# A change to a kernel

A Trainium2 kernel in Tile. Each change is traced through the code before it is run; then its result is given, and at the end why.

## The inputs

From the reference program:

~~~python
D_MODEL = 1024
BATCH = 1
SEQ = 256
DEPTH = 1
RET_WIDTH = D_MODEL
RET_HEADS = 8
RET_HEAD_DIM = RET_WIDTH // RET_HEADS
RET_CHUNK = 128
ROPE_BASE = 10000.0
LRU_WIDTH = D_MODEL
LRU_BLOCKS = 8
LRU_BLOCK_DIM = LRU_WIDTH // LRU_BLOCKS
LRU_C = 8.0
CONV_WIDTH = 4
MIX_WIDTH = RET_WIDTH + LRU_WIDTH
IN_SPLITS = (RET_WIDTH, 2 * RET_WIDTH, 3 * RET_WIDTH, 4 * RET_WIDTH, 4 * RET_WIDTH + LRU_WIDTH)
IN_WIDTH = 4 * RET_WIDTH + 2 * LRU_WIDTH
NORM_EPS = 1e-6
DEPTH_2 = 2
CTX_LEN = 256
GRID_W = 64
N_BRANCH = 3
BRANCH_W = D_MODEL // 2
HEAD_DIM = 64
ML_HEADS = 4
ML_HEAD_DIM = BRANCH_W // ML_HEADS
ML_CHUNK = 64
GQA_HEADS = BRANCH_W // HEAD_DIM
GQA_KV_HEADS = 2
GQA_GROUP = GQA_HEADS // GQA_KV_HEADS
NA_HEADS = BRANCH_W // HEAD_DIM
NA_WIN_R = 8
NA_WIN_C = 16
Q_BLOCK = 128
ROPE_THETA = 10000.0
FFN_DIM = ((8 * D_MODEL // 3 + 127) // 128) * 128
CONV_K = 3
EPS = 1e-6
IN_SPLITS_2 = tuple(sum(IN_SIZES[:i + 1]) for i in range(len(IN_SIZES) - 1))
def setup_inputs(seed=0):
    out = dict(first_inputs(seed))
    for name, value in second_inputs(seed + 1).items():
        if name != "x":
            out[name + "_2"] = value
    return out
def setup_inputs(seed=0):
    import zlib
    import numpy as np
    out = dict(_drawn_inputs(seed))
    spreads = {}
    factors = {'conv_b': 2.829,
     'gate_a_b': 34.225,
     'gate_x_b': 23.445,
     'g_post_ffn_2': 2.762,
     'g_ml_out_2': 3.097,
     'g_q_2': 8.0,
     'g_k_2': 8.0,
     'na_rpb_2': 25.557,
     'conv_b_2': 5.458}
    for name, (base, spread) in spreads.items():
        noise = np.random.default_rng([zlib.crc32(name.encode()), seed]).standard_normal(out[name].shape)
        drawn = base * np.exp(spread * noise) if base else spread * noise
        out[name] = jnp.asarray(drawn.astype(out[name].dtype))
    for name, factor in factors.items():
        out[name] = (out[name] * factor).astype(out[name].dtype)
    return out
~~~

## The kernel

This version passes the check below. Parts that the changes do not touch are left out, as marked.

~~~python
import math
from contextlib import ExitStack
import concourse.bass as bass
import concourse.tile as tile
# ... lines 5 to 10 stand in the diff
PSUM = bass.MemoryType.PSUM
DRAM = bass.MemoryType.DRAM
P = 128
T = 256
D = 1024
KT = 8
# ... lines 17 to 22 stand in the diff
    PARAMS[name] = (NPARAM, n)
    NPARAM += n
_param("norm_in_g", 8)
# ... lines 26 to 41 left out
class Kern:
    def __init__(self, tc, A, es):
        self.tc, self.nc, self.A, self.es = tc, tc.nc, A, es
        self.n = 0
        self.cp = es.enter_context(tc.tile_pool(name="const", bufs=1))
        self.wp = es.enter_context(tc.tile_pool(name="weights", bufs=3))
        self.ps = es.enter_context(tc.tile_pool(name="psum", bufs=2, space=PSUM))
        self.dp = es.enter_context(tc.tile_pool(name="dram", bufs=1, space=DRAM))
# ... lines 50 to 52 left out
    def bank(self, tag, bufs):
        return self.ps.tile([P, 512], F32, name=self.nm("ps" + tag), tag="ps" + tag, bufs=bufs)
    def tl(self, pool, shape, tag, bufs=1, dt=F32):
        return pool.tile(shape, dt, name=self.nm(tag), tag=tag, bufs=bufs)
    def param(self, name):
        o, n = PARAMS[name]
        return self.prm[:, o : o + n]
    def weights(self, src):
        nc = self.nc
# ... lines 62 to 75 stand in the diff
        mm(ps, a[0], b[1], start=False, stop=False)
        mm(ps, a[1], b[0], start=False, stop=last)
    def gemm_feat(self, w, x, c0, c1, kts=KT, off=0):
        hi, lo = w
        ps = self.bank("g", 3)[:, : c1 - c0]
        for kt in range(kts):
            k = slice(off + kt * P, off + (kt + 1) * P)
            self.mm3(ps, (hi[:, k], lo[:, k]), x(kt, slice(c0, c1)), kt == 0, kt == kts - 1)
        return ps
    def gemm_tok(self, src, x, seqs, cols=(0, 256), order=None):
        c0, c1 = cols
        n = c1 - c0
        pss = {s: self.bank("g", 3)[:, : 2 * n].rearrange("p (t c) -> p t c", t=2) for s in seqs}
        nk = src.shape[-1] // 256
        order = order or list(range(0, nk, 4))
        done = 0
        for k0 in order:
            hi, lo = self.weights(src[:, k0 * 256 : min(nk, k0 + 4) * 256])
            hi = hi.rearrange("p (k c) -> p k c", c=256)
            lo = lo.rearrange("p (k c) -> p k c", c=256)
            m = hi.shape[1]
            for s in seqs:
                for t in range(2):
                    for j in range(m):
                        r = slice(s * T + t * P, s * T + (t + 1) * P)
# ... lines 101 to 129 stand in the diff
                for t in range(2):
                    kt = 2 * kp + j
                    nc.tensor.transpose(pt[:, j * T + t * P : j * T + (t + 1) * P], ys[t][:, kt * P : (kt + 1) * P], self.idn)
            for j in range(2):
                kt = 2 * kp + j
                src = pt[:, j * T : (j + 1) * T]
                g = gain[:, kt : kt + 1]
                h = hi[:, kt, c0 : c0 + T]
                l = lo[:, kt, c0 : c0 + T]
                if shift is None:
                    nc.scalar.activation(h, src, AF.Copy, scale=g)
# ... lines 141 to 164 stand in the diff
        nc.gpsimd.dma_start(out=self.mlmask, in_=A["ml_mask"])
        self.modT = [self.cp.tile([P, 48, 2], F32, name=f"modT{l}") for l in range(2)]
        self.cv = self.cp.tile([P, KT, 32], F32, name="cv")
# ... lines 168 to 202 stand in the diff
            for r in range(2):
                nc.vector.scalar_tensor_tensor(sc[:, i, r], mt[:, 24 * i + 8 : 24 * i + 16, r], 1.0, self.param(f"{g0}{l}"), ALU.add, ALU.mult)
                nc.vector.tensor_tensor(gg[:, i, r], mt[:, 24 * i + 16 : 24 * i + 24, r], self.param(f"{g1}{l}"), ALU.mult)
        pt = self.bank("t", 2)
        nc.tensor.transpose(pt[:32, :P], gg.rearrange("p i r k -> p (i r k)"), self.idn)
# ... lines 208 to 214 stand in the diff
    def first_block(self):
# ... lines 216 to 227 stand in the diff
            dec = cst[:, 2 * T :].rearrange("p (h c) -> p h c", h=KT)
            gw = self.tl(pa, [P, 16, P], "gw")
            nc.gpsimd.dma_start(out=gw[:, 0:8], in_=A["gate_a_w"].rearrange("n i o -> i n o"))
            nc.gpsimd.dma_start(out=gw[:, 8:16], in_=A["gate_x_w"].rearrange("n i o -> i n o"))
            gob = self.tl(pa, [P, D], "gob")
# ... lines 233 to 240 stand in the diff
            nc.scalar.activation(sp, sp, AF.Exp, scale=-1.0)
# ... lines 242 to 248 stand in the diff
            qT = self.tl(pa, [P, KT, T], "qT")
            kT = self.tl(pa, [P, KT, T], "kT")
# ... lines 251 to 253 left out
            cb = self.param("conv_b")
            def xn(kt, r):
# ... lines 256 to 261 stand in the diff
                nc.scalar.activation(xc, ps, AF.Identity, scale=cw[:, 3, n : n + 1], bias=cb[:, n : n + 1])
                for j in (1, 2, 3):
                    nc.vector.scalar_tensor_tensor(xc[:, j:], ps[:, : T - j], cw[:, 3 - j, n : n + 1], xc[:, j:], ALU.mult, ALU.add)
                pg = self.bank("s", 2)
# ... lines 266 to 310 stand in the diff
                nc.tensor.matmul(s[:, T:384], kT[:, h, P:T], qT[:, h, P:T], start=True, stop=True)
                pT = self.tl(pa, [P, 384], "pT", 2)
# ... lines 313 to 318 left out
                bs = self.tl(pa, [P, 2, 6], "bs", 2)
                mv = self.tl(pa, [P, 2, 2], "mv", 2)
                for t in range(2):
# ... lines 322 to 328 stand in the diff
                pt = self.bank("t", 2)
                for t in range(2):
# ... lines 331 to 348 stand in the diff
        (eng or self.nc.sync).dma_start(out=t, in_=src)
        return t
    def row(self, pool, tag, src, n, bufs=1):
        return self.load(pool, [P, n], tag, src.broadcast_to([P, n]), bufs)
    def new_h(self):
        hh = self.tl(self.hp, [P, KT, 512], "hh", 1, F32R)
        hl = self.tl(self.hp, [P, KT, 512], "hl", 1, F32R)
        self.hh, self.hl = hh, hl
        self.h = lambda kt, r: (hh[:, kt, r], hl[:, kt, r])
    def pre_norm(self, x, pool, l, i, s, xs=None):
        self.norm_to_feat(x, pool, self.hh, self.hl, s * T, self.sc[l][:, i, s], self.shift(l, i, s), xs)
    def softmax_pv(self, pool, units, vs, keys, ps_out, evac):
# ... lines 361 to 363 left out
        for j, unit in enumerate(units):
# ... lines 365 to 384 left out
            pTs.append(pT)
        for k in range(nk):
# ... lines 387 to 394 stand in the diff
            gp = es.enter_context(self.tc.tile_pool(name=f"gqa{l}", bufs=1))
            gq, gk = (self.row(gp, n, A["rows"][l : l + 1, o : o + 64], 64) for n, o in (("gq", 512), ("gk", 576)))
# ... lines 397 to 412 left out
            def heads(ps, nh, s, g, tab, scale):
# ... lines 414 to 416 left out
                sq = self.tl(gp, [P, 512], "sq", 1)
# ... lines 418 to 424 stand in the diff
                        v3(qn)[:, tt * nh : (tt + 1) * nh], pv[:, tt], ss[:, tt * nh : (tt + 1) * nh].unsqueeze(2).broadcast_to([P, nh, 64]), ALU.mult
# ... lines 426 to 459 left out
            for g in range(2):
                pss = self.gemm_tok(A[f"w_aq{l}"][g], self.h, qs)
                for s in qs:
# ... lines 463 to 466 left out
                    for hp in range(2):
                        pt = self.bank("t", 2)
                        for j in range(2):
                            for tt in range(2):
                                nc.tensor.transpose(
                                    pt[:, j * T + tt * P : j * T + (tt + 1) * P],
                                    st[:, tt * 4 + 2 * hp + j].bitcast(F32).rearrange("p c f -> p (c f)"),
                                    self.idn,
# ... lines 475 to 480 stand in the diff
                    kv = pr // 2
                    def unit(qt, j):
                        ps = self.bank("s", 2)
                        for i, ss in enumerate(ks):
# ... lines 485 to 510 stand in the diff
                    W = 8 * 7 * P
                    for qt in range(2):
                        for rr in range(2):
                            r = 2 * qt + rr
# ... lines 515 to 520 stand in the diff
                pq = self.gemm_feat(self.weights(A[f"w_nqk{l}"][pr]), self.h, 0, nq)
# ... lines 522 to 529 left out
                kk = []
                for j in range(2):
# ... lines 532 to 542 stand in the diff
                    def unit(qt, j):
                        ps = self.bank("s", 2)
                        for c in range(2):
                            nc.tensor.matmul(ps[:, :n], q[j][:, s * T + qt * P : s * T + (qt + 1) * P], kk[j][c][:, ks], start=c == 0, stop=c == 1)
                        if s == 0:
# ... lines 548 to 569 stand in the diff
            nc.scalar.activation(u, gz[64:128], AF.Abs, bias=gb[64:128])
            nc.vector.tensor_scalar(lf, gz[64:128], gb[64:128], 0.0, ALU.add, ALU.min)
# ... lines 572 to 595 left out
            for g in range(2):
                pss = self.gemm_tok(A[f"w_mv{l}"][g], self.h, (0, 1))
                for s in (0, 1):
                    for t in range(2):
# ... lines 600 to 606 stand in the diff
                    if t is None:
                        t = self.tl(mp, [P, 512], "ub", 4)
# ... lines 609 to 616 left out
                k = self.tl(mp, [P, 512], "mk", 2)
                ps = self.gemm_feat(self.weights(A[f"w_mqk{l}"][h]), self.h, 0, nq)
# ... lines 619 to 624 stand in the diff
                    cs = slice(tj * P, (tj + 1) * P)
                    s = self.bank("s", 2)
# ... lines 627 to 643 left out
                    nc.vector.reciprocal(den, den)
# ... lines 645 to 664 stand in the diff
                        nc.vector.scalar_tensor_tensor(v, v, ss[:, 4 * t + h : 4 * t + h + 1], gs[s][:, t, h * P : (h + 1) * P], ALU.mult, ALU.mult)
                for hp in range(2):
                    pt = self.bank("t", 2)
# ... lines 668 to 670 left out
                    for j in range(2):
                        h = 2 * hp + j
# ... lines 673 to 690 stand in the diff
        nc, A, tc = self.nc, self.A, self.tc
        nq = len(qs) * T
        src = [self.xd[0], A["ctx"][0] if l == 0 else self.xd[1]]
# ... lines 694 to 741 stand in the diff
            cb = self.param(f"conv_b_2{l}")
            mid = []
            with ExitStack() as es2:
                tp = es2.enter_context(tc.tile_pool(name=f"ffnt{l}", bufs=1))
                for i in range(22):
                    ag = []
                    for n in (i, 22 + i):
# ... lines 749 to 753 left out
                        nc.vector.scalar_tensor_tensor(u3[:, :, 1:], p3[:, :, : T - 1], cw[:, 0, n : n + 1], u3[:, :, 1:], ALU.mult, ALU.add)
# ... lines 755 to 777 stand in the diff
        self.new_h()
# ... lines 779 to 784 left out
        self.layer(1, (0,), out)
# ... lines 786 to 798 stand in the diff
    return np.ascontiguousarray(w.reshape(k // P, P, n // P, P).transpose(2, 1, 0, 3)).reshape(n // P, P, -1)
# ... lines 800 to 805 left out
    I = {k: np.asarray(v) for k, v in inputs.items()}
    A = {"x": I["x"], "ident": np.eye(P, dtype=f32)}
# ... lines 808 to 860 left out
        A[n] = I[n]
# ... lines 862 to 884 left out
~~~

## The check

Each version is built for the chip and then run in the instruction-level simulator with its race detector on. The run must end, and the outputs must be finite and agree with the reference within bounds. A version can fail by a data race, a semaphore race, a deadlock, NaN or inf, wrong values, a read of memory that it has not written, or a refusal by the build. The simulator fills memory that was never written with NaN and refuses most reads of bytes that still belong to an earlier tile. Tile gives a tile its slot at its first write; tiles of one tag take their slots in the order in which the code first writes them, while other ready work may be reordered; a deadlock over slots is found when the kernel is built.

## Change 1, to the kernel above

~~~diff
--- before.py
+++ after.py
@@ -5,6 +5,7 @@
 from concourse import mybir
 F32 = mybir.dt.float32
 F32R = mybir.dt.float32r
+I32 = mybir.dt.int32
 AF = mybir.ActivationFunctionType
 ALU = mybir.AluOpType
 AX = mybir.AxisListType
@@ -17,6 +18,7 @@
 EPS = 1e-6
 HEAD_SCALE = 64**-0.5
 PARAMS = {}
+FILLS = [[(1, 1, 2), 1, (2, 1, 1)], [(3, 0, 2), 1, (3, 0, 1)]]
 NPARAM = 0
 def _param(name, n):
     global NPARAM
@@ -62,14 +64,19 @@
         n = src.shape[-1]
         raw = self.tl(self.wp, [P, 1024], "wr", 4)[:, :n]
         nc.sync.dma_start(out=raw, in_=src)
-        hi = self.tl(self.wp, [P, 1024], "wh", 3, F32R)[:, :n]
-        lo = self.tl(self.wp, [P, 1024], "wl", 3, F32R)[:, :n]
+        hi = self.tl(self.wp, [P, 1024], "wh", 4, F32R)[:, :n]
+        lo = self.tl(self.wp, [P, 1024], "wl", 4, F32R)[:, :n]
         nc.scalar.copy(hi, raw)
         nc.vector.tensor_tensor(lo, raw, hi.bitcast(F32), ALU.subtract)
         return hi, lo
-    def split(self, hi, lo, src):
-        self.nc.scalar.copy(hi, src)
-        self.nc.vector.tensor_tensor(lo, src, hi.bitcast(F32), ALU.subtract)
+    def split(self, hi, lo, src, scale=None):
+        nc = self.nc
+        if scale is None:
+            nc.scalar.copy(hi, src)
+            nc.vector.tensor_tensor(lo, src, hi.bitcast(F32), ALU.subtract)
+        else:
+            nc.scalar.activation(hi, src, AF.Copy, scale=scale)
+            nc.vector.scalar_tensor_tensor(lo, src, scale, hi.bitcast(F32), ALU.mult, ALU.subtract)
     def mm3(self, ps, a, b, first, last):
         mm = self.nc.tensor.matmul
         mm(ps, a[0], b[0], start=first, stop=False)
@@ -101,29 +108,33 @@
                         self.mm3(pss[s][:, t], x(k0 + j, r), (hi[:, j, c0:c1], lo[:, j, c0:c1]), done + j + t == 0, done + j + 1 == nk and t == 1)
             done += m
         return pss
-    def rstd(self, out, ss, n):
-        self.nc.scalar.activation(out, ss, AF.Ln, scale=1.0 / n, bias=self.eps)
-        self.nc.scalar.activation(out, out, AF.Exp, scale=-0.5)
-    def mean_sq(self, pool, x):
+    def fill(self, n):
+        for _ in range(n):
+            i = next((i for i, (ready, _) in enumerate(self.fillers) if ready()), None)
+            if i is None:
+                return
+            self.fillers.pop(i)[1]()
+    def rstd(self, pool, out, ss, n):
         nc = self.nc
-        n = x.shape[-1] // 512
-        bs = self.tl(pool, [P, n, 6], "nbs", 2)
-        for i in range(n):
-            nc.vector.bn_stats(bs[:, i], x[:, i * 512 : (i + 1) * 512])
-        mv = self.tl(pool, [P, 2], "nmv", 2)
-        nc.vector.bn_aggr(mv, bs)
-        ms = self.tl(pool, [P, 1], "nms", 4)
-        nc.vector.scalar_tensor_tensor(ms, mv[:, 0:1], mv[:, 0:1], mv[:, 1:2], ALU.mult, ALU.add)
-        return ms
+        k = ss.shape[-1]
+        v, w, t = (self.tl(pool, [P, 8], f"rstd{i}", 2)[:, :k] for i in range(3))
+        nc.vector.tensor_scalar(v, ss, 1.0 / n, EPS, ALU.mult, ALU.add)
+        nc.vector.tensor_scalar(t.bitcast(I32), v.bitcast(I32), 1, None, ALU.logical_shift_right)
+        nc.vector.tensor_scalar(t.bitcast(I32), t.bitcast(I32), -1, 0x5F3759DF, ALU.mult, ALU.add)
+        for i in range(3):
+            nc.vector.tensor_tensor(w, t, t, ALU.mult)
+            nc.vector.scalar_tensor_tensor(w, w, -0.5, v, ALU.mult, ALU.mult)
+            nc.vector.scalar_tensor_tensor(out if i == 2 else t, w, 1.5, t, ALU.add, ALU.mult)
     def norm_to_feat(self, x, pool, hi, lo, c0, gain, shift=None, xs=None):
         nc = self.nc
-        ys = []
+        ys = xs or [self.tl(pool, [P, D], "nxs", 2) for _ in range(2)]
+        ss = self.tl(pool, [P, 2], "nss", 2)
+        r = self.tl(pool, [P, 2], "nrs", 2)
         for t in range(2):
-            r = self.tl(pool, [P, 1], "nrs", 4)
-            self.rstd(r, self.mean_sq(pool, x[t]), 1.0)
-            y = xs[t] if xs else self.tl(pool, [P, D], "nxs", 2)
-            nc.vector.tensor_scalar(y, x[t], r, None, ALU.mult)
-            ys.append(y)
+            nc.scalar.activation(ys[t], x[t], AF.Square, accum_out=ss[:, t : t + 1])
+        self.rstd(pool, r, ss, D)
+        for t in range(2):
+            nc.vector.tensor_scalar(ys[t], x[t], r[:, t : t + 1], None, ALU.mult)
         for kp in range(4):
             pt = self.bank("t", 2)
             for j in range(2):
@@ -141,24 +152,22 @@
                     nc.vector.scalar_tensor_tensor(l, src, g, h.bitcast(F32), ALU.mult, ALU.subtract)
                 else:
                     s = shift[:, kt : kt + 1]
-                    tmp = self.tl(pool, [P, T], "ntmp", 3)
-                    nc.vector.tensor_scalar(tmp, src, g, s, ALU.mult, ALU.add)
-                    nc.scalar.copy(h, tmp)
+                    tmp = self.tl(pool, [P, T], "ntmp", 2)
+                    if j == 0:
+                        nc.vector.tensor_scalar(tmp, src, g, s, ALU.mult, ALU.add)
+                        nc.scalar.copy(h, tmp)
+                    else:
+                        nc.scalar.activation(tmp, src, AF.Identity, scale=g, bias=s)
+                        nc.scalar.copy(h, tmp)
                     nc.vector.tensor_tensor(l, tmp, h.bitcast(F32), ALU.subtract)
-    def sigmoid(self, out, src):
-        nc = self.nc
-        nc.scalar.activation(out, src, AF.Exp, scale=-1.0)
-        nc.scalar.activation(out, out, AF.Ln, bias=1.0)
-        nc.scalar.activation(out, out, AF.Exp, scale=-1.0)
+    def tanh2(self, out, src):
+        self.nc.scalar.activation(out, src, AF.Tanh, scale=0.5)
     def setup(self):
         nc, A = self.nc, self.A
-        nc.scalar.preload_act_table_set("natural_log_exp_and_others")
-        self.prm = self.cp.tile([P, NPARAM + 2], F32, name="prm")
-        nc.gpsimd.dma_start(out=self.prm[:, :NPARAM], in_=A["prm"])
-        self.eps = self.prm[:, NPARAM : NPARAM + 1]
-        self.tiny = self.prm[:, NPARAM + 1 : NPARAM + 2]
-        nc.gpsimd.memset(self.eps, EPS)
-        nc.gpsimd.memset(self.tiny, 1e-37)
+        nc.scalar.preload_act_table_set("exp_and_others")
+        self.fillers = []
+        self.prm = self.cp.tile([P, NPARAM], F32, name="prm")
+        nc.scalar.dma_start(out=self.prm, in_=A["prm"])
         self.idn = self.cp.tile([P, P], F32, name="idn")
         nc.gpsimd.dma_start(out=self.idn, in_=A["ident"])
         self.mlmask = self.cp.tile([P, 2, P], F32, name="mlmask")
@@ -168,35 +177,44 @@
         nc.vector.memset(self.cv, 0.0)
         for r, n in enumerate(("c_2", "c_ctx_2")):
             c = self.param(n)
-            self.sigmoid(self.cv[:, :, r], c)
-            nc.vector.tensor_tensor(self.cv[:, :, r], self.cv[:, :, r], c, ALU.mult)
+            v = self.cv[:, :, r]
+            self.tanh2(v, c)
+            nc.vector.scalar_tensor_tensor(v, v, 1.0, c, ALU.add, ALU.mult)
+            nc.vector.tensor_scalar(v, v, 0.5, None, ALU.mult)
         self.xd = [self.dp.tile([T, D], F32, name=f"xd{s}") for s in range(2)]
         self.gd = [self.dp.tile([4, D], F32, name=f"gd{l}") for l in range(2)]
         self.rpbd = [self.dp.tile([64, 8 * 7 * P], F32, name=f"rpbd{l}") for l in range(2)]
-        for l in range(2):
-            nc.sync.dma_start(out=self.rpbd[l], in_=A["rpb"][l : l + 1].broadcast_to([64, 8 * 7 * P]))
+        self.sc = {}
         self.sigd = self.dp.tile([24, P, 512], F32, name="sigd")
         self.ud = self.dp.tile([8, 512], F32, name="ud")
     def modulation(self, l):
+        st = {}
+        return [lambda m=m, kt=kt: self.mod_piece(l, st, m, kt) for m in range(6) for kt in range(KT)] + [lambda: self.mod_end(l)]
+    def mod_piece(self, l, st, m, kt):
+        nc = self.nc
+        if kt == 0:
+            st["ps"] = self.bank("m", 1)
+        ps = st["ps"]
+        raw = self.tl(self.wp, [P, 1024], "wr", 4)
+        nc.sync.dma_start(out=raw, in_=self.A[f"w_mod{l}"][m * KT + kt])
+        for j in range(4):
+            nc.tensor.matmul(ps[32 * j : 32 * j + 32, 0:T], self.cv[:, kt], raw[:, j * T : (j + 1) * T], start=kt == 0, stop=kt == KT - 1)
+        if kt < KT - 1:
+            return
+        mt = self.modT[l]
+        bm = self.param(f"b_mod_2{l}")
+        row = self.tl(self.cp, [P, T], "mrow", 1)
+        nc.scalar.copy(row, ps[:, :T])
+        pt = self.bank("t", 2)
+        for b in range(2):
+            nc.tensor.transpose(pt[:, b * P : (b + 1) * P], row[:, b * P : (b + 1) * P], self.idn)
+        src = pt[:, :T].rearrange("p (b j r) -> p j b r", b=2, j=4)[:, :, :, 0:2]
+        dst = mt[:, m * 8 : (m + 1) * 8].rearrange("p (j b) r -> p j b r", b=2)
+        for r in range(2):
+            nc.vector.tensor_tensor(dst[:, :, :, r], src[:, :, :, r], bm[:, m * 8 : (m + 1) * 8].rearrange("p (j b) -> p j b", b=2), ALU.add)
+    def mod_end(self, l):
         nc = self.nc
         mt = self.modT[l]
-        bm = self.param(f"b_mod_2{l}")
-        for m in range(6):
-            ps = self.bank("m", 1)
-            for kt in range(KT):
-                raw = self.tl(self.wp, [P, 1024], "mr", 2)
-                nc.sync.dma_start(out=raw, in_=self.A[f"w_mod{l}"][m * KT + kt])
-                for j in range(4):
-                    nc.tensor.matmul(ps[32 * j : 32 * j + 32, 0:T], self.cv[:, kt], raw[:, j * T : (j + 1) * T], start=kt == 0, stop=kt == KT - 1)
-            row = self.tl(self.cp, [P, T], "mrow", 1)
-            nc.scalar.copy(row, ps[:, :T])
-            pt = self.bank("t", 2)
-            for b in range(2):
-                nc.tensor.transpose(pt[:, b * P : (b + 1) * P], row[:, b * P : (b + 1) * P], self.idn)
-            src = pt[:, :T].rearrange("p (b j r) -> p j b r", b=2, j=4)[:, :, :, 0:2]
-            dst = mt[:, m * 8 : (m + 1) * 8].rearrange("p (j b) r -> p j b r", b=2)
-            for r in range(2):
-                nc.vector.tensor_tensor(dst[:, :, :, r], src[:, :, :, r], bm[:, m * 8 : (m + 1) * 8].rearrange("p (j b) -> p j b", b=2), ALU.add)
         sc = self.cp.tile([P, 2, 2, 8], F32, name=f"mgain{l}")
         gg = self.cp.tile([P, 2, 2, 8], F32, name=f"mgate{l}")
         for i, (g0, g1) in enumerate((("g_pre_mix_2", "g_post_mix_2"), ("g_pre_ffn_2", "g_post_ffn_2"))):
@@ -208,7 +226,6 @@
         row = self.tl(self.cp, [32, P], "grow", 1)
         nc.vector.tensor_copy(row, pt[:32, :P])
         nc.gpsimd.dma_start(out=self.gd[l].rearrange("a (k p) -> (a k) p", p=P), in_=row)
-        self.sc = getattr(self, "sc", {})
         self.sc[l] = sc
     def shift(self, l, i, s):
         return self.modT[l][:, 24 * i : 24 * i + 8, s]
@@ -216,12 +233,12 @@
         nc, A, tc = self.nc, self.A, self.tc
         with ExitStack() as es:
             pa = es.enter_context(tc.tile_pool(name="fa", bufs=1))
+            self.x0 = [self.load(pa, [P, D], "xin", A["x"][0, t * P : (t + 1) * P], 2, (nc.sync, nc.scalar)[t]) for t in range(2)]
+            self.setup()
             xh = self.tl(pa, [P, KT, T], "xh", 1, F32R)
             xl = self.tl(pa, [P, KT, T], "xl", 1, F32R)
-            x = [self.tl(pa, [P, D], f"x{t}") for t in range(2)]
-            for t in range(2):
-                nc.sync.dma_start(out=x[t], in_=A["x"][0, t * P : (t + 1) * P])
-            self.norm_to_feat(x, pa, xh, xl, 0, self.param("norm_in_g"))
+            self.norm_to_feat(self.x0, pa, xh, xl, 0, self.param("norm_in_g"))
+            self.fillers += [(lambda: True, f) for f in self.modulation(0)]
             cst = self.tl(pa, [P, 2 * T + KT * 384], "cst")
             nc.gpsimd.dma_start(out=cst, in_=A["cst_a"])
             cosT, sinT = cst[:, 0:T], cst[:, T : 2 * T]
@@ -233,8 +250,8 @@
             nc.gpsimd.dma_start(out=gob, in_=A["norm_out_g"].rearrange("(o d) -> o d", o=1).broadcast_to([P, D]))
             lam = self.param("lru_lambda")
             nb = self.tl(pa, [P, 16], "nb")
-            nc.vector.tensor_scalar(nb[:, 0:8], self.param("gate_a_b"), -1.0, None, ALU.mult)
-            nc.vector.tensor_scalar(nb[:, 8:16], self.param("gate_x_b"), -1.0, None, ALU.mult)
+            nc.vector.tensor_scalar(nb[:, 0:8], self.param("gate_a_b"), 0.5, None, ALU.mult)
+            nc.vector.tensor_scalar(nb[:, 8:16], self.param("gate_x_b"), 0.5, None, ALU.mult)
             sp = self.tl(pa, [P, 8], "sp")
             sp2 = self.tl(pa, [P, 8], "sp2")
             nc.scalar.activation(sp, lam, AF.Abs)
@@ -242,7 +259,7 @@
             nc.scalar.activation(sp, sp, AF.Ln, bias=1.0)
             nc.vector.tensor_scalar(sp2, lam, -1.0, 0.0, ALU.mult, ALU.max)
             nc.vector.tensor_tensor(sp, sp, sp2, ALU.add)
-            nc.vector.tensor_scalar(sp2, sp, -16.0, None, ALU.mult)
+            nc.vector.tensor_scalar(sp2, sp, -4.0, None, ALU.mult)
             nc.vector.tensor_scalar(sp, sp, -8.0, None, ALU.mult)
             mh = self.tl(pa, [P, 16, T], "mh", 1, F32R)
             ml = self.tl(pa, [P, 16, T], "ml", 1, F32R)
@@ -256,6 +273,8 @@
                 return xh[:, kt, r], xl[:, kt, r]
             def w_in(i):
                 return self.weights(A["w_in"][i])
+            ga = [self.tl(pa, [P, D], "nxs", 2) for _ in range(2)]
+            gx = [self.tl(pa, [P, D], "xin", 2) for _ in range(2)]
             for n in range(8):
                 ps = self.gemm_feat(w_in(n), xn, 0, T)
                 xc = self.tl(pa, [P, T], "xc", 2)
@@ -266,45 +285,45 @@
                 nc.tensor.matmul(pg[:, 0:T], gw[:, n], xc, start=True, stop=True)
                 nc.tensor.matmul(pg[:, T:], gw[:, 8 + n], xc, start=True, stop=True)
                 ri = self.tl(pa, [P, 512], "ri", 2)
-                nc.scalar.activation(ri[:, :T], pg[:, :T], AF.Exp, scale=-1.0, bias=nb[:, n : n + 1])
-                nc.scalar.activation(ri[:, T:], pg[:, T:], AF.Exp, scale=-1.0, bias=nb[:, 8 + n : 9 + n])
-                nc.scalar.activation(ri, ri, AF.Ln, bias=1.0)
-                nc.scalar.activation(ri, ri, AF.Exp, scale=-1.0)
-                a = self.tl(pa, [P, T], "ga", 2)
-                m = self.tl(pa, [P, T], "gm", 2)
-                nc.scalar.activation(a, ri[:, :T], AF.Exp, scale=sp[:, n : n + 1])
-                nc.scalar.activation(m, ri[:, :T], AF.Exp, scale=sp2[:, n : n + 1])
+                nc.scalar.activation(ri[:, :T], pg[:, :T], AF.Tanh, scale=0.5, bias=nb[:, n : n + 1])
+                nc.scalar.activation(ri[:, T:], pg[:, T:], AF.Tanh, scale=0.5, bias=nb[:, 8 + n : 9 + n])
+                a, m, ix = ga[n // 4][:, n % 4 * T : (n % 4 + 1) * T], hl[:, n], gx[n // 4][:, n % 4 * T : (n % 4 + 1) * T]
+                nc.scalar.activation(a, ri[:, :T], AF.Exp, scale=sp2[:, n : n + 1], bias=sp2[:, n : n + 1])
+                nc.scalar.activation(m, ri[:, :T], AF.Exp, scale=sp[:, n : n + 1], bias=sp[:, n : n + 1])
                 nc.vector.tensor_scalar(m, m, 1.0, -1.0, ALU.min, ALU.add)
-                nc.scalar.activation(m, m, AF.Ln, scale=-1.0, bias=self.tiny)
-                nc.scalar.activation(m, m, AF.Exp, scale=0.5)
-                nc.gpsimd.tensor_tensor(xc, ri[:, T:], xc, ALU.mult)
-                nc.vector.tensor_tensor(m, m, xc, ALU.mult)
-                nc.vector.tensor_tensor_scan(hl[:, n], a, m, 0.0, ALU.mult, ALU.add)
-            for h in range(8):
+                nc.vector.scalar_tensor_tensor(ix, ri[:, T:], 1.0, xc, ALU.add, ALU.mult)
                 for dst, base in ((qT, 8), (kT, 16)):
-                    ps = self.gemm_feat(w_in(base + h), xn, 0, T)
+                    ps = self.gemm_feat(w_in(base + n), xn, 0, T)
                     t1 = self.tl(pa, [P, T], "rt", 2)
                     nc.vector.tensor_tensor(t1, ps, cosT, ALU.mult)
                     t2 = self.tl(pa, [P, T], "rt2", 2)
                     nc.vector.tensor_tensor(t2[0:64], ps[64:128], sinT[64:128], ALU.mult)
                     nc.vector.tensor_tensor(t2[64:128], ps[0:64], sinT[0:64], ALU.mult)
-                    nc.gpsimd.tensor_tensor(dst[:, h], t1, t2, ALU.add)
+                    nc.gpsimd.tensor_tensor(dst[:, n], t1, t2, ALU.add)
+                self.fill(2)
+            nc.scalar.activation(hl.rearrange("p n t -> p (n t)"), hl.rearrange("p n t -> p (n t)"), AF.Sqrt, scale=-0.25)
+            for n in range(8):
+                c = slice(n % 4 * T, (n % 4 + 1) * T)
+                nc.vector.tensor_tensor(hl[:, n], hl[:, n], gx[n // 4][:, c], ALU.mult)
+                nc.vector.tensor_tensor_scan(hl[:, n], ga[n // 4][:, c], hl[:, n], 0.0, ALU.mult, ALU.add)
             for g in range(4):
                 ps = self.gemm_tok(A["w_v"][g], xn, (0,))[0]
                 nc.scalar.copy(v[:, :, g * T : (g + 1) * T], ps)
+                self.fill(2)
             def gate(i, n_out):
                 ps = self.gemm_feat(w_in(i), xn, 0, T)
                 sg = self.tl(pa, [P, T], "sg", 3)
-                self.sigmoid(sg, ps)
-                nc.vector.tensor_tensor(sg, ps, sg, ALU.mult)
+                self.tanh2(sg, ps)
+                nc.vector.scalar_tensor_tensor(sg, sg, 1.0, ps, ALU.add, ALU.mult)
                 return sg
             def put(kt, y):
                 self.split(mh[:, kt], ml[:, kt], y)
             for n in range(8):
                 sg = gate(32 + n, n)
                 y = self.tl(pa, [P, T], "y", 2)
-                nc.vector.tensor_tensor(y, hl[:, n], sg, ALU.mult)
+                nc.vector.scalar_tensor_tensor(y, sg, 0.5, hl[:, n], ALU.mult, ALU.mult)
                 put(8 + n, y)
+                self.fill(1)
             for h in range(8):
                 s = self.bank("s", 2)
                 nc.tensor.matmul(s[:, 0:T], kT[:, h, 0:P], qT[:, h], start=True, stop=True)
@@ -322,7 +341,7 @@
                     nc.vector.bn_stats(bs[:, t], o[:, t * P : (t + 1) * P])
                     nc.vector.bn_aggr(mv[:, t], bs[:, t])
                 rs = self.tl(pa, [P, 2], "grs", 2)
-                self.rstd(rs, mv[:, :, 1], 1.0)
+                self.rstd(pa, rs, mv[:, :, 1], 1.0)
                 on = self.tl(pa, [P, 2, P], "on", 2)
                 for t in range(2):
                     nc.vector.tensor_scalar(on[:, t], o[:, t * P : (t + 1) * P], mv[:, t, 0:1], rs[:, t : t + 1], ALU.subtract, ALU.mult)
@@ -331,18 +350,25 @@
                     nc.tensor.transpose(pt[:, t * P : (t + 1) * P], on[:, t], self.idn)
                 sg = gate(24 + h, h)
                 y = self.tl(pa, [P, T], "y", 2)
-                nc.vector.tensor_tensor(y, pt[:, :T], sg, ALU.mult)
+                nc.vector.scalar_tensor_tensor(y, sg, 0.5, pt[:, :T], ALU.mult, ALU.mult)
                 put(h, y)
+                self.fill(1)
             acc = [self.tl(pa, [P, D], "nxs", 2) for _ in range(2)]
+            x = [self.load(pa, [P, D], "xin", A["x"][0, t * P : (t + 1) * P], 2) for t in range(2)]
             for g in range(4):
                 ps = self.gemm_tok(A["w_out"][g], lambda kt, r: (mh[:, kt, r], ml[:, kt, r]), (0,), order=(8, 12, 0, 4))[0]
                 for t in range(2):
                     cs = slice(g * T, (g + 1) * T)
                     nc.vector.tensor_tensor(acc[t][:, cs], ps[:, t], x[t][:, cs], ALU.add)
+                self.fill(1)
+            self.fill(99)
+            ss = self.tl(pa, [P, 2], "nss", 2)
+            r = self.tl(pa, [P, 2], "nrs", 2)
             for t in range(2):
-                r = self.tl(pa, [P, 1], "nrs", 4)
-                self.rstd(r, self.mean_sq(pa, acc[t]), 1.0)
-                nc.vector.scalar_tensor_tensor(x[t], acc[t], r, gob, ALU.mult, ALU.mult)
+                nc.scalar.activation(x[t], acc[t], AF.Square, accum_out=ss[:, t : t + 1])
+            self.rstd(pa, r, ss, D)
+            for t in range(2):
+                nc.vector.scalar_tensor_tensor(x[t], acc[t], r[:, t : t + 1], gob, ALU.mult, ALU.mult)
                 nc.sync.dma_start(out=self.xd[0][t * P : (t + 1) * P], in_=x[t])
     def load(self, pool, shape, tag, src, bufs=1, eng=None):
         t = self.tl(pool, shape, tag, bufs)
@@ -387,8 +413,8 @@
             for j in range(2):
                 nc.tensor.matmul(ps_out[64 * j : 64 * j + 64, :T], vs[j](k), pTs[j][:, k], start=k == 0, stop=k == nk - 1)
     def new_y(self):
-        return [(self.tl(self.ap, [P, 512], "yh", 6, F32R), self.tl(self.ap, [P, 512], "yl", 6, F32R)) for _ in range(4)]
-    def gqa(self, l, qs):
+        return [(self.tl(self.ap, [P, 512], "yh", 4, F32R), self.tl(self.ap, [P, 512], "yl", 4, F32R)) for _ in range(4)]
+    def gqa(self, l, qs, fills):
         nc, A = self.nc, self.A
         y = self.new_y()
         with ExitStack() as es:
@@ -418,7 +444,7 @@
                 nc.scalar.activation(sq[:, :n].rearrange("p (t c) -> p t c", t=2), ps, AF.Square)
                 ss = self.tl(gp, [P, 8], "hss", 2)[:, : 2 * nh]
                 nc.vector.tensor_reduce(ss, v3(sq), AX.X, ALU.add)
-                self.rstd(ss, ss, 64)
+                self.rstd(gp, ss, ss, 64)
                 qn = self.tl(gp, [P, 512], "qn", 2)
                 for tt in range(2):
                     nc.vector.tensor_tensor(
@@ -475,6 +501,7 @@
                                 )
                         qT[s, 2 * g + hp] = self.tl(gp, [P, 2, T], "aqT", 8, F32R)
                         nc.scalar.copy(qT[s, 2 * g + hp].rearrange("p c t -> p (c t)"), pt)
+            self.fill(fills[2])
             for s in qs:
                 ks = (0, 1) if s == 0 else (1,)
                 for pr in range(4):
@@ -485,26 +512,28 @@
                             for c in range(2):
                                 nc.tensor.matmul(ps[:, i * T : (i + 1) * T], qT[s, pr][:, j, qt * P : (qt + 1) * P], kT[ss, kv][:, c], start=c == 0, stop=c == 1)
                         return ps[:, : len(ks) * T]
+                    self.fill(fills[s])
                     po = self.bank("g", 3)
                     v = lambda k: vt[ks[k // 2]][:, k % 2, kv * 64 : kv * 64 + 64]
                     self.softmax_pv(gp, [lambda qt, j=j: unit(qt, j) for j in range(2)], [v, v], T * len(ks), po, "ad")
                     r = slice(s * T, (s + 1) * T)
                     self.split(y[pr][0][:, r], y[pr][1][:, r], po[:, :T])
         return y
-    def na(self, l, qs):
+    def na(self, l, qs, fills):
         nc, A = self.nc, self.A
         y = self.new_y()
         nq = len(qs) * T
         with ExitStack() as es:
             pp = es.enter_context(self.tc.tile_pool(name=f"na{l}", bufs=1))
             mask = self.load(pp, [P, 64], "nmask", A["na_mask"])
+            nc.sync.dma_start(out=self.rpbd[l], in_=A["rpb"][l : l + 1].broadcast_to([64, 8 * 7 * P]))
             vt = {s: self.tl(pp, [P, 2, 512], "nv", 2) for s in (0, 1)}
-            bias = None
             for g in range(2):
                 pss = self.gemm_tok(A[f"w_nv{l}"][g], self.h, (0, 1))
                 for s in (0, 1):
                     nc.scalar.copy(vt[s][:, :, g * T : (g + 1) * T], pss[s])
-            for pr in range(4):
+            biases = []
+            def prepare(pr):
                 if pr % 2 == 0:
                     bias = self.tl(pp, [P, 4, 2, 4, 64], "nbias", 2)
                     rd = self.rpbd[l]
@@ -515,6 +544,7 @@
                             for h in range(4):
                                 src = bass.AP(tensor=rd.tensor, offset=rd.offset + (2 * pr + h) * 7 * P + (3 - r) * P + 63, ap=[[W - 1, 64], [P, 4], [1, 64]])
                                 nc.sync.dma_start(out=bias[64 * rr : 64 * rr + 64, h, qt], in_=src)
+                    biases.append(bias)
                     nc.gpsimd.tensor_tensor(
                         bias.rearrange("p a b c d -> p (a b c) d"), bias.rearrange("p a b c d -> p (a b c) d"), mask.unsqueeze(1).broadcast_to([P, 32, 64]), ALU.add
                     )
@@ -532,11 +562,18 @@
                     kh = self.tl(pp, [P, 512], "nkh", 4, F32R)
                     kl = self.tl(pp, [P, 512], "nkl", 4, F32R)
                     src = pk[64 * j : 64 * j + 64]
-                    nc.scalar.copy(kh[0:64], src)
-                    nc.vector.tensor_tensor(kl[0:64], src, kh[0:64].bitcast(F32), ALU.subtract)
-                    nc.gpsimd.tensor_copy(kh[64:128], kh[0:64])
-                    nc.gpsimd.tensor_copy(kl[64:128], kl[0:64])
+                    for c in range(2):
+                        r = slice(64 * c, 64 * c + 64)
+                        nc.scalar.copy(kh[r], src)
+                        nc.vector.tensor_tensor(kl[r], src, kh[r].bitcast(F32), ALU.subtract)
                     kk.append((kh, kl))
+                return q, kk
+            nxt = prepare(0)
+            for pr in range(4):
+                q, kk = nxt
+                if pr < 3:
+                    nxt = prepare(pr + 1)
+                bias = biases[pr // 2]
                 for s in qs:
                     ks = slice(0, 512) if s == 0 else slice(T, 512)
                     n = ks.stop - ks.start
@@ -548,22 +585,25 @@
                             b = bias[:, 2 * (pr % 2) + j, qt].rearrange("p r c -> p (r c)")
                             nc.vector.tensor_tensor(ps[:, :T], ps[:, :T], b, ALU.add)
                         return ps[:, :n]
+                    self.fill(fills[s])
                     po = self.bank("g", 3)
                     vf = lambda k, j: vt[s if n == T else k // 2][:, k % 2, (2 * pr + j) * 64 : (2 * pr + j + 1) * 64]
                     self.softmax_pv(pp, [lambda qt, j=j: unit(qt, j) for j in range(2)], [lambda k, j=j: vf(k, j) for j in range(2)], n, po, "a")
                     r = slice(s * T, (s + 1) * T)
                     self.split(y[pr][0][:, r], y[pr][1][:, r], po[:, :T])
         return y
-    def mlstm(self, l, qs):
+    def mlstm(self, l, qs, fills):
         nc, A = self.nc, self.A
         y = self.new_y()
         nq = len(qs) * T
         with ExitStack() as es:
             mp = es.enter_context(self.tc.tile_pool(name=f"ml{l}", bufs=1))
             gml = self.row(mp, "gml", A["rows"][l : l + 1, 0:512], 512)
+            nc.gpsimd.tensor_scalar(gml, gml, 0.5, None, ALU.mult)
             gz = self.gemm_feat(self.weights(A[f"w_g{l}"]), self.h, 0, 512)
             gb = self.param(f"gates{l}")
-            ig, lf, u, B, M = (self.tl(mp, [64, 512], n) for n in ("ig", "lf", "gu", "gB", "gM"))
+            lf, u, B, M = (self.tl(mp, [P, 512], "md", 4)[0:64] for _ in range(4))
+            ig = self.tl(mp, [P, 512], "dg", 4)[0:64]
             ones = self.tl(mp, [64, T], "ones")
             nc.gpsimd.memset(ones, 1.0)
             nc.scalar.activation(ig, gz[0:64], AF.Identity, bias=gb[0:64])
@@ -600,7 +640,14 @@
                         nc.scalar.copy(vt[s][:, t, 2 * g : 2 * g + 2, 0:P], pss[s][:, t].rearrange("p (h f) -> p h f", f=P))
             hb = {s: self.tl(mp, [P, 2, 4, P], "hb", 2) for s in qs}
             tiles = [0, 1] + ([2, 3] if 1 in qs else [])
-            for h in range(4):
+            gs = {s: self.tl(mp, [P, 2, 512], "gs", 2) for s in qs}
+            for g in range(2):
+                pss = self.gemm_tok(A[f"w_mo{l}"][g], self.h, qs)
+                for s in qs:
+                    gv = gs[s][:, :, g * T : (g + 1) * T]
+                    self.tanh2(gv, pss[s])
+                    nc.vector.scalar_tensor_tensor(gv, gv, 1.0, gml[:, g * T : (g + 1) * T].unsqueeze(1).broadcast_to([P, 2, T]), ALU.add, ALU.mult)
+            def prepare(h):
                 ub, dg = [], []
                 for d in range(2):
                     t = self.load(mp, [P, 512], "ub", self.ud[4 * d + h : 4 * d + h + 1, :nq].broadcast_to([P, nq]), 4) if nq == 512 else None
@@ -619,6 +666,13 @@
                 nc.scalar.copy(q[:, :nq], ps)
                 ps = self.gemm_feat(self.weights(A[f"w_mqk{l}"][4 + h]), self.h, 0, 512)
                 nc.scalar.activation(k, ps, AF.Copy, scale=P**-0.5)
+                return ub, dg, q, k
+            nxt = prepare(0)
+            for h in range(4):
+                ub, dg, q, k = nxt
+                if h < 3:
+                    nxt = prepare(h + 1)
+                self.fill(fills)
                 for tj in tiles:
                     order = {0: [1, 0, 2, 3], 1: [0, 1, 2, 3], 2: [2, 3], 3: [2, 3]}[tj]
                     rng = {0: ((1, 4), (0, 4)), 1: ((0, 4), (1, 4)), 2: ((0, 1), (0, 2)), 3: ((0, 2), (1, 2))}[tj]
@@ -645,20 +699,13 @@
                     dst = hb[tj // 2][:, tj % 2, h]
                     nc.scalar.activation(dst, o[:, 0:P], AF.Copy, scale=den[:, 0:1])
                     nc.vector.scalar_tensor_tensor(dst, o[:, T : T + P], den[:, 1:2], dst, ALU.mult, ALU.add)
-            gs = {s: self.tl(mp, [P, 2, 512], "gs", 2) for s in qs}
-            for g in range(2):
-                pss = self.gemm_tok(A[f"w_mo{l}"][g], self.h, qs)
-                for s in qs:
-                    gv = gs[s][:, :, g * T : (g + 1) * T]
-                    self.sigmoid(gv, pss[s])
-                    nc.gpsimd.tensor_tensor(gv, gv, gml[:, g * T : (g + 1) * T].unsqueeze(1).broadcast_to([P, 2, T]), ALU.mult)
             for s in qs:
                 ss = self.tl(mp, [P, 8], "mss", 2)
                 for t in range(2):
                     for h in range(4):
                         junk = self.tl(mp, [P, P], "mjunk", 1)
                         nc.scalar.activation(junk, hb[s][:, t, h], AF.Square, accum_out=ss[:, 4 * t + h : 4 * t + h + 1])
-                self.rstd(ss, ss, P)
+                self.rstd(mp, ss, ss, P)
                 for t in range(2):
                     for h in range(4):
                         v = hb[s][:, t, h]
@@ -673,18 +720,24 @@
                         r = slice(s * T, (s + 1) * T)
                         self.split(y[h][0][:, r], y[h][1][:, r], pt[:, j * T : (j + 1) * T])
         return y
-    def post(self, pool, l, i, o, s, src, dst, nxt):
+    def take(self, pool, ps, o, ss, l, i, s, g):
         nc = self.nc
-        G = self.row(pool, "G", self.gd[l][2 * i + s : 2 * i + s + 1], D, 1)
-        xs = []
+        c = slice(g * T, (g + 1) * T)
+        G = self.row(pool, "G", self.gd[l][2 * i + s : 2 * i + s + 1, c], T, 3)
         for t in range(2):
-            x = self.load(pool, [P, D], "res", src[t * P : (t + 1) * P], 2)
-            r = self.tl(pool, [P, 1], "prs", 4)
-            self.rstd(r, self.mean_sq(pool, o[:, t]), 1.0)
-            nc.vector.scalar_tensor_tensor(o[:, t], o[:, t], r, G, ALU.mult, ALU.mult)
-            nc.vector.tensor_tensor(x, x, o[:, t], ALU.add)
-            nc.sync.dma_start(out=dst[t * P : (t + 1) * P], in_=x)
-            xs.append(x)
+            junk = self.tl(pool, [P, T], "tjunk", 1)
+            nc.scalar.activation(junk, ps[:, t], AF.Square, accum_out=ss[:, t, g : g + 1])
+        nc.vector.tensor_tensor(o[:, :, c], ps, G.unsqueeze(1).broadcast_to([P, 2, T]), ALU.mult)
+    def post(self, pool, o, ss, s, src, dst, nxt):
+        nc = self.nc
+        r = self.tl(pool, [P, 2], "prs", 2)
+        s2 = self.tl(pool, [P, 2], "pss", 2)
+        xs = [self.load(pool, [P, D], "res", src[t * P : (t + 1) * P], 2) for t in range(2)]
+        nc.vector.tensor_reduce(s2, ss, AX.X, ALU.add)
+        self.rstd(pool, r, s2, D)
+        for t in range(2):
+            nc.vector.scalar_tensor_tensor(xs[t], o[:, t], r[:, t : t + 1], xs[t], ALU.mult, ALU.add)
+            nc.sync.dma_start(out=dst[t * P : (t + 1) * P], in_=xs[t])
         if nxt:
             self.pre_norm(xs, pool, nxt[0], nxt[1], s, [o[:, 0], o[:, 1]])
     def layer(self, l, qs, out):
@@ -694,48 +747,56 @@
         with ExitStack() as es:
             self.ap = ap = es.enter_context(tc.tile_pool(name=f"mix{l}", bufs=1))
             acc = self.tl(ap, [P, KT, nq], "acc")
-            def gates(n):
-                for d in range(KT):
-                    ps = self.gemm_feat(self.weights(A[f"w_zg{l}"][n * KT + d]), self.h, 0, nq)
-                    sg = self.tl(ap, [P, 512], "sgw", 2)[:, :nq]
-                    self.sigmoid(sg, ps)
-                    nc.sync.dma_start(out=self.sigd[n * KT + d, :, :nq], in_=sg)
-            def project(n, y, first, put=None):
-                for dp in range(4):
-                    w = self.weights(A[f"w_br{l}"][n * 4 + dp])
-                    for j in range(2):
-                        d = 2 * dp + j
-                        sg = self.tl(ap, [P, 512], "sgr", 2)[:, :nq]
-                        nc.sync.dma_start(out=sg, in_=self.sigd[n * KT + d, :, :nq])
-                        ps = self.gemm_feat(w, lambda kt, r: (y[kt][0][:, r], y[kt][1][:, r]), 0, nq, 4, j * 512)
-                        if first:
-                            nc.vector.tensor_tensor(acc[:, d], ps, sg, ALU.mult)
-                        else:
-                            nc.vector.tensor_tensor(sg, ps, sg, ALU.mult)
-                            eng = nc.vector if put else nc.gpsimd
-                            eng.tensor_tensor(acc[:, d], acc[:, d], sg, ALU.add)
-                        if put:
-                            put(d)
-            ya = self.gqa(l, qs)
-            gates(1)
-            project(1, ya, True)
-            ym = self.mlstm(l, qs)
-            gates(0)
-            project(0, ym, False)
-            yn = self.na(l, qs)
-            gates(2)
+            def gates(n, d):
+                ps = self.gemm_feat(self.weights(A[f"w_zg{l}"][n * KT + d]), self.h, 0, nq)
+                sg = self.tl(ap, [P, 512], "sgw", 2)[:, :nq]
+                self.tanh2(sg, ps)
+                nc.sync.dma_start(out=self.sigd[n * KT + d, :, :nq], in_=sg)
+            def project(n, dp, first=False, put=None):
+                w = self.weights(A[f"w_br{l}"][n * 4 + dp])
+                y = ys[n]
+                for j in range(2):
+                    d = 2 * dp + j
+                    sg = self.tl(ap, [P, 512], "sgr", 2)[:, :nq]
+                    nc.sync.dma_start(out=sg, in_=self.sigd[n * KT + d, :, :nq])
+                    ps = self.gemm_feat(w, lambda kt, r: (y[kt][0][:, r], y[kt][1][:, r]), 0, nq, 4, j * 512)
+                    if first:
+                        nc.vector.scalar_tensor_tensor(acc[:, d], sg, 1.0, ps, ALU.add, ALU.mult)
+                    else:
+                        nc.vector.scalar_tensor_tensor(sg, sg, 1.0, ps, ALU.add, ALU.mult)
+                        eng = nc.vector if put else nc.gpsimd
+                        eng.tensor_tensor(acc[:, d], acc[:, d], sg, ALU.add)
+                    if put:
+                        put(d)
+            ys = {}
+            F = self.fillers
+            F += [(lambda: True, lambda d=d: gates(1, d)) for d in range(KT)]
+            F += [(lambda: 1 in ys, lambda dp=dp: project(1, dp, True)) for dp in range(4)]
+            F += [(lambda: True, lambda d=d: gates(0, d)) for d in range(KT)]
+            F += [(lambda: 0 in ys, lambda dp=dp: project(0, dp)) for dp in range(4)]
+            F += [(lambda: True, lambda d=d: gates(2, d)) for d in range(KT)]
+            f = FILLS[l]
+            ys[1] = self.gqa(l, qs, f[0])
+            ys[0] = self.mlstm(l, qs, f[1])
+            ys[2] = self.na(l, qs, f[2])
+            self.fill(99)
+            if l == 0:
+                F += [(lambda: True, g) for g in self.modulation(1)]
             pp = es.enter_context(tc.tile_pool(name=f"post{l}", bufs=1))
             mh = self.tl(pp, [P, KT, nq], "mgh", 1, F32R)
             ml = self.tl(pp, [P, KT, nq], "mgl", 1, F32R)
-            project(2, yn, False, lambda d: self.split(mh[:, d], ml[:, d], acc[:, d]))
+            for dp in range(4):
+                project(2, dp, put=lambda d: self.split(mh[:, d], ml[:, d], acc[:, d], 0.5))
             o = {s: self.tl(pp, [P, 2, D], f"o{s}") for s in qs}
+            ss = {s: self.tl(pp, [P, 2, 4], f"oss{s}") for s in qs}
             for g in range(4):
                 pss = self.gemm_tok(A[f"w_o{l}"][g], lambda kt, r: (mh[:, kt, r], ml[:, kt, r]), qs)
                 for s in qs:
-                    nc.scalar.copy(o[s][:, :, g * T : (g + 1) * T], pss[s])
+                    self.take(pp, pss[s], o[s], ss[s], l, 0, s, g)
             self.new_h()
             for s in qs:
-                self.post(pp, l, 0, o[s], s, src[s], self.xd[s], (l, 1))
+                self.post(pp, o[s], ss[s], s, src[s], self.xd[s], (l, 1))
+            self.fill(7)
         with ExitStack() as es:
             fp = es.enter_context(tc.tile_pool(name=f"ffn{l}", bufs=1))
             cw = self.param(f"conv_w_2{l}").rearrange("p (j n) -> p j n", j=3)
@@ -755,23 +816,27 @@
                         nc.vector.scalar_tensor_tensor(u3[:, :, : T - 1], p3[:, :, 1:], cw[:, 2, n : n + 1], u3[:, :, : T - 1], ALU.mult, ALU.add)
                         ag.append(u)
                     sg = self.tl(tp, [P, 512], "fsg", 2)[:, :nq]
-                    self.sigmoid(sg, ag[1])
+                    self.tanh2(sg, ag[1])
                     nc.gpsimd.tensor_tensor(ag[0], ag[0], ag[1], ALU.mult)
-                    nc.vector.tensor_tensor(sg, sg, ag[0], ALU.mult)
+                    nc.vector.scalar_tensor_tensor(sg, sg, 1.0, ag[0], ALU.add, ALU.mult)
+                    if l == 0 and i < 14:
+                        self.fill(3 if i < 13 else 2)
                     h = self.tl(fp, [P, nq], "midh", 22, F32R)
                     lo = self.tl(fp, [P, nq], "midl", 22, F32R)
-                    self.split(h, lo, sg)
+                    self.split(h, lo, sg, 0.5)
                     mid.append((h, lo))
             pp = es.enter_context(tc.tile_pool(name=f"post2{l}", bufs=1))
             f = {s: self.tl(pp, [P, 2, D], f"o{s}") for s in qs}
+            ss = {s: self.tl(pp, [P, 2, 4], f"oss{s}") for s in qs}
             for g in range(4):
                 pss = self.gemm_tok(A[f"w_dn{l}"][g], lambda kt, r: (mid[kt][0][:, r], mid[kt][1][:, r]), qs)
                 for s in qs:
-                    nc.scalar.copy(f[s][:, :, g * T : (g + 1) * T], pss[s])
+                    self.take(pp, pss[s], f[s], ss[s], l, 1, s, g)
+            self.fill(99)
             if l == 0:
                 self.new_h()
             for s in qs:
-                self.post(pp, l, 1, f[s], s, self.xd[s], self.xd[s] if l == 0 else out, (1, 0) if l == 0 else None)
+                self.post(pp, f[s], ss[s], s, self.xd[s], self.xd[s] if l == 0 else out, (1, 0) if l == 0 else None)
     def second_block(self, out):
         nc, A, tc = self.nc, self.A, self.tc
         self.hp = self.es.enter_context(tc.tile_pool(name="h", bufs=1))
@@ -786,13 +851,10 @@
 def body(tc, A, out, stage=99):
     with ExitStack() as es:
         k = Kern(tc, A, es)
-        k.setup()
         k.first_block()
         if stage == 0:
             tc.nc.sync.dma_start(out=out[0], in_=k.xd[0])
             return
-        k.modulation(0)
-        k.modulation(1)
         k.second_block(out[0])
 def feat(w, np):
     k, n = w.shape
~~~

### Trace

1. The hunks, in order.
- `I32` and `FILLS` are added.
- `weights`: tags `wh`, `wl` go from 3 to 4 slots; `split` gains `scale`.
- `fill` is added; `rstd` becomes a VectorE Newton iteration on tags `rstd0..2`; `mean_sq` goes.
- `norm_to_feat`: Square with `accum_out` into `nss`; `ntmp` 3 to 2; `j == 1` moves to ScalarE.
- `sigmoid` becomes `tanh2`; `setup` changes table set, drops `eps` and `tiny`.
- `modulation` becomes 49 closures; tag `mr` is replaced by `wr`; bank `m` stays.
- `first_block`: tag `xin` (2 slots), `ga` on `nxs`, `gx` on `xin`, new gate algebra, one Sqrt over `hl`, `fill` calls.
- `new_y`: `yh`, `yl` 6 to 4.
- `gqa`, `na`, `mlstm`: fills, `prepare` one trip ahead; `kl` is now written on both halves by VectorE; gate tiles move to tags `md`, `dg`; `gs` moves up.
- `take` and `post`; `layer` builds filler lists; `body` drops the direct calls.

2. `rstd`, operands. Scratch is `[P, 8][:, :k]`; callers give k = 2, `2 * nh` (already cut from a `[P, 8]` tile) and 8. All fit. The seed line is `tensor_scalar(t.bitcast(I32), t.bitcast(I32), -1, 0x5F3759DF, ALU.mult, ALU.add)`. The Trainium skill, "VectorE: DVE Perf Modes", states that integer operands are converted to fp32 and are exact only below 2^24. The values lie near 2^29 to 2^31, so rounding is up to 128 units of the pattern, about 1.5e-5 relative on a seed already 3.4e-2 off. Three iterations give about 1.8e-3, 5e-6, then fp32 rounding. The result stays under 2^31. `v` is positive through `EPS`. Whether the builder accepts an int32 `mult` with these immediates, the Trainium skill does not say.

3. `rstd` in place (`ss, ss`): `ss` is read only by the first line, `out` is written only at `i == 2`. Closed.

4. Gate algebra. With t = tanh(0.5·z + 0.5·b), sigmoid = (1+t)/2. `a = exp(sp2·t + sp2)` with `sp2 = -4·sp` equals exp(-8·sp·r). `sp2` is computed before `sp` is scaled by -8, so `m = exp(-8·sp·(1+t)) = a²`. `min(m,1) - 1 ≤ 0`, and Sqrt with `scale=-0.25` gives 0.5·sqrt(1-a²), whose 0.5 pairs with `ix = (1+t)·xc`. The argument is never negative. The other halves are paid by `0.5` in `y`, `gml`, `cv` and `split(..., 0.5)`. In `post`, `ss` holds squares of the raw `ps` and `o = ps·G`, so `o·r + x` matches the old product.

5. Does `xin` or `nxs` deadlock? `xin`: `x0` (2), last read in `norm_to_feat`; `gx` (2), first written at n = 0 and n = 4, last read in the scan loop; `x` (2), loaded later. `nxs`: `ys`, then `ga`, then `acc`. Every pair is dead before the next pair is written, and `x` is reloaded from `A["x"]`, so the residual is intact.

6. Filler count in `first_block`: 16 + 8 + 8 + 8 + 4 = 44; `fill(99)` runs the last 5, `mod_end(0)` included, before `self.sc[0]` is used. Bank `m` stays open over 8 pieces, and no other printed code takes tag `m`. Banks: g 3, t 2, s 2, m 1 = 8. In the head loop `fill(1)` follows the last read of `pt`. `raw` in `mod_piece` is read at once, so sharing `wr` holds no slot.

7. `modulation(1)`: 7 + 13·3 + 2 = 48 pieces, and `fill(99)` runs `mod_end(1)` before `post` calls `pre_norm` for layer 1. `take` reads `gd[0]` in layer 0, written at step 6.

8. Fillers in `layer`, l = 0. `gqa`: 2 + 4·1 + 4·1 = 10: eight `gates(1)`, then `gates(0,0)`, `gates(0,1)`, since `1 in ys` is false. `mlstm`: 4 fills, which pop `project(1, 0..3)`, now first ready. `na`: 4·2 + 4·1 = 12: six `gates(0)`, four `project(0)`, two `gates(2)`. Each `project` follows all eight gates of its branch, so `sigd` is written before it is read, and `first=True` runs first on `acc`.

9. Does `yh` with 4 slots deadlock? `mlstm` first writes its `y` in the closing `split`, after the four `project(1)` fills released the `gqa` tiles. `na` first writes `y[0]` at pr = 0, s = 0, after only `fill(2)`: `gates(0,2)`, `gates(0,3)`. All four slots then hold the `mlstm` tiles. Their readers are `project(0, 0..3)`; each reads all four (`kts` = 4), so no slot frees until `project(0,3)`.

10. Order by hand, l = 0: pr0 s0 fills gates 2, 3; pr0 s1 gate 4; pr1 s0 gates 5, 6; pr1 s1 gate 7; pr2 s0 projects 0, 1; pr2 s1 project 2; pr3 s0 project 3. So `split(y[0]...)` waits for a slot until `project(0,3)` has run. Waiting alone is not fatal, because other ready work may be reordered; what matters is what the wait holds.

11. The split reads `po = self.bank("g", 3)`. `po` of pr0 s0 holds one `g` slot until `y[0]` is written. `gates(0,4)` takes and frees a second. `po` of pr0 s1 holds a second slot, waiting on the same `y[0]`. `prepare(2)`, `gates(0,5)`, `gates(0,6)` cycle through the third. `po` of pr1 s0 takes the third and waits on `y[1]`, which has no slot. The next `g` tile in code order is that of `gates(0,7)`, and behind it those of every `project(0)`. Tiles of one tag are first written in code order, so the `po` tiles cannot be deferred past them. Cycle: `project(0)` needs a `g` bank, the banks wait on `yh`/`yl` slots, the slots wait on `project(0,3)`.

12. Is `ys[0]` truly still live? `F += [(lambda: 0 in ys, ... project(0, dp))]` becomes ready only after `mlstm` returns, and six `gates(0)` stand ahead of it in the list. Nothing closes step 11. Layer 1 differs: `gqa` fills 2 + 12, leaving `gates(2,6..7)`, but layer 0 comes first.

13. Remaining places. `kl[64:128]` takes `src` from PSUM and `kh[r]` from SBUF, one PSUM input; at c ≠ j the starts differ, across memories. `md` and `dg` are shared with uses in lines left out (572 to 595, 609 to 616, 627 to 643), so their slot counts cannot be run. `prepare` ahead needs 4 `nkh` slots, 2 `nbias`, 4 `ub`, 2 `mk`: all present. SBUF: `wh`/`wl` add 8 KiB, `mr` frees 8 KiB, `yh`/`yl` free 8 KiB; the total cannot be formed.

14. Weighing. The slot cycle of step 11 follows from printed lines on every schedule and is found when the kernel is built. A refusal over the integer immediates, mismatched tags or space would come no later, but rests on nothing printed. The forecast is a deadlock in `na` of layer 0, between tags `yh`/`yl` and bank tag `g`.

Verdict before the run: it deadlocks (chance of passing: 4 in 100).

### Result

The version deadlocked.

~~~text
DeadlockException: Deadlock detected!
Tile sgr_1388_7645 (needed by I-7646, InstDMACopy from kernel.py::761) is waiting for a slot of tag 'sgr' of pool 'mix0' (bufs=2); all of that tag's slots are held by sgr_1381_7605, sgr_1383_7622.
Tile yh_1171_6491 (needed by I-7060, InstTensorCopy from kernel.py::75) is waiting for a slot of tag 'yh' of pool 'mix0' (bufs=4); all of that tag's slots are held by yh_919_4979, yh_921_4981, yh_923_4983, yh_925_4985.
Tile wh_1386_7641 (needed by I-7643, InstTensorCopy from kernel.py::69) is waiting for a slot of tag 'wh' of pool 'weights' (bufs=4); all of that tag's slots are held by wh_1337_7418, wh_1365_7521, wh_1371_7558, wh_1379_7601.
Tile psg_1339_7422 (needed by I-7423, InstMatmult from kernel.py::82) is waiting for a slot of tag 'psg' of pool 'psum' (bufs=3); all of that tag's slots are held by psg_1237_6977, psg_1265_7096, psg_1313_7331.
Tile wr_1480_8032 (needed by I-8033, InstDMACopy from kernel.py::66) is waiting for a slot of tag 'wr' of pool 'weights' (bufs=4); all of that tag's slots are held by wr_1385_7639, wr_1415_7764, wr_1445_7873, wr_1452_7913.
Tile pT_1404_7717 (needed by I-7735, InstTensorCopy from kernel.py::408) is waiting for a slot of tag 'pT' of pool 'na0' (bufs=3); all of that tag's slots are held by pT_1342_7451, pT_1353_7482, pT_1393_7680.
Tile pst_1428_7817 (needed by I-7818, InstMatmult from kernel.py::404) is waiting for a slot of tag 'pst' of pool 'psum' (bufs=2); all of that tag's slots are held by pst_1409_7730, pst_1414_7748.
Tile p_1442_7858 (needed by I-7860, InstActivation from kernel.py::399) is waiting for a slot of tag 'p' of pool 'na0' (bufs=3); all of that tag's slots are held by p_1426_7812, p_1431_7827, p_1437_7843.
If the tiles on a line above must be live at the same time, raise bufs= for their tag or give some of them another tag.
  line 943, in kernel: with tile.TileContext(nc) as tc:
~~~

## Trying a fix

Step 11 found this cycle. The message's `yh_1171_6491` is `y[0]` in `na`, its four slots held by the `mlstm` tiles; `psg_1339_7422` waits on three banks, the held `po` tiles. The `wh`, `sgr`, `wr`, `pT`, `pst` and `p` lines are likely the queue behind it. The repair must issue every `project(0)` before the first `po`, which `FILLS` decides for both layers.

~~~diff
--- before.py
+++ after.py
@@ -19,5 +19,5 @@
 HEAD_SCALE = 64**-0.5
 PARAMS = {}
-FILLS = [[(1, 1, 2), 1, (2, 1, 1)], [(3, 0, 2), 1, (3, 0, 1)]]
+FILLS = [[(1, 1, 2), 3, (4, 1, 1)], [(3, 0, 2), 2, (4, 0, 1)]]
 NPARAM = 0
 def _param(name, n):
~~~

In layer 0, `mlstm` now takes 12 fillers: `project(1)`, the six `gates(0)` left, two `gates(2)`. The first `fill(4)` in `na` takes all of `project(0)` before any `po`. Layer 1 takes 8, then the same four. `yh` and `yl` keep 4 slots, so no space is added. The risk is a fault hidden behind this one: slot order in left-out lines, the `rpbd` write now close to its reads, or the integer seed in `rstd`. Chance of passing: 72 in 100.

The patched version passed the check.

The run confirms that issuing all of `project(0)` before the first `po` of `na` cures the fault for the check; the patched version was not run on a chip. It gives up some interleaving: in layer 0 no filler is left for `na` at pr = 2 and 3. The "must" above is too strict: the cycle of step 11 needs all three `g` banks held, so by the printed lines it would be enough that every `project(0)` comes while at most two `po` tiles wait. Layer 1 held only one `po` across its projects, so its changed counts are not shown to be needed. `FILLS` must be recounted if a filler is added.

## Why change 1 failed

A slot frees only after its tile's last reader, and tiles of one tag are first written in code order. The second half of the rule comes from the description of the check. So writes that wait for a slot must not between them hold all the slots of a tag that the readers before that slot need, unless those readers come first in code order. Before the change `project(0, ym, False)` stood ahead of `na`, so every reader of the `mlstm` tiles preceded the first `po` there.

On a chip. The build stops while the instructions are being ordered, so no program exists and nothing reaches a chip.

The trace in hindsight. Step 12 is false in one clause: in layer 1 the 14 fills of `gqa` run the eight `gates(1, d)` and `gates(0, 0..5)`, so the gates that are left begin with `gates(0, 6..7)`, not `gates(2, 6..7)`. The forecast did not rest on it. Step 11 decided it, on the fill order of step 10. Step 11 passes over the left-out body of `softmax_pv`, so step 14 says too much where it lets the cycle follow from printed lines alone; the message bears the cycle out. The patched version differs only in the counts of `FILLS`, so its pass settles the open doubts for the check: the int32 `mult` with immediates of step 2 builds and gives values within bounds, the `md` and `dg` slots of step 13 suffice, and SBUF fits. The trace named no second fault.

To carry over. When a change cuts a tag's `bufs` or defers that tag's last readers into a later stage, find the first write that must wait for a slot and count the slots of other tags, such as PSUM banks, that the waiting writes hold. If they fill a tag that the deferred readers need before those readers come in code order, the slots form a cycle.
